# Expert gate/up weight streaming in the MoE tile loop: two parts per conditional load, with load semaphores and waits regrouped to match

A Trainium2 kernel in raw Bass, reviewed for correctness before it was run.

## The reference

~~~python
import math
import jax, jax.numpy as jnp
from jax import lax
import numpy as np
D_MODEL = 1024
BATCH = 1
SEQ = 128
DEPTH = 2
DEC_BATCH = 1
DEC_SEQ = 512
PAST_LEN = 128
GRID_W = 64
HEAD_DIM = 64
AXIS_DIM = HEAD_DIM // 2
GQA_HEADS = 8
GQA_KV_HEADS = 2
DIFF_HEADS = 4
FOURIER_GROUPS = 4
FOURIER_GROUP_DIM = 128
FOURIER_WIDTH = FOURIER_GROUPS * FOURIER_GROUP_DIM
GQA_WIDTH = GQA_HEADS * HEAD_DIM
GQA_KV_WIDTH = GQA_KV_HEADS * HEAD_DIM
DIFF_QK_WIDTH = DIFF_HEADS * 2 * HEAD_DIM
DIFF_V_WIDTH = DIFF_HEADS * 2 * HEAD_DIM
N_BRANCHES = 3
IN_WIDTH = (FOURIER_WIDTH + GQA_WIDTH + 2 * GQA_KV_WIDTH + 2 * DIFF_QK_WIDTH
            + DIFF_V_WIDTH + N_BRANCHES * D_MODEL)
N_EXPERTS = 16
N_EXPERT_GROUPS = 4
EXPERTS_PER_GROUP = N_EXPERTS // N_EXPERT_GROUPS
TOP_K = 2
D_EXPERT = 256
ROPE_THETA = 10000.0
Q_BLOCK = 128
EPS = 1e-6
kernel_name = 'hybrid_fourier_gqa_diffattn_moe_prefix_dit_step'
F32 = jnp.float32
def _split_points():
    sizes = (FOURIER_WIDTH, GQA_WIDTH, GQA_KV_WIDTH, GQA_KV_WIDTH,
             DIFF_QK_WIDTH, DIFF_QK_WIDTH, DIFF_V_WIDTH, N_BRANCHES * D_MODEL)
    pts, acc = [], 0
    for s in sizes[:-1]:
        acc += s
        pts.append(acc)
    return pts
def rms_norm(x, g):
    xf = x.astype(F32)
    y = xf * lax.rsqrt(jnp.mean(xf * xf, axis=-1, keepdims=True) + EPS)
    return (y * g.astype(F32)).astype(x.dtype)
def adaln(cond, w_mod_l, b_mod_l):
    m = jax.nn.silu(cond) @ w_mod_l + b_mod_l
    return jnp.split(m, 6, axis=-1)
def modulate(h, shift, scale):
    return h * (1 + scale[:, None, :]) + shift[:, None, :]
def axial_rope(n_tokens):
    rows = n_tokens // GRID_W
    row = jnp.repeat(jnp.arange(rows), GRID_W).astype(F32)
    col = jnp.tile(jnp.arange(GRID_W), rows).astype(F32)
    inv = ROPE_THETA ** (-(jnp.arange(AXIS_DIM // 2, dtype=F32) * 2.0 / AXIS_DIM))
    ang_r = row[:, None] * inv[None, :]
    ang_c = col[:, None] * inv[None, :]
    ang = jnp.concatenate([ang_r, ang_r, ang_c, ang_c], axis=-1)
    return jnp.cos(ang), jnp.sin(ang)
def _rotate_half_axial(x):
    x1, x2, x3, x4 = jnp.split(x, 4, axis=-1)
    return jnp.concatenate([-x2, x1, -x4, x3], axis=-1)
def apply_rope(x, cos, sin):
    shp = (1, x.shape[1]) + (1,) * (x.ndim - 3) + (HEAD_DIM,)
    xf = x.astype(F32)
    return (xf * cos.reshape(shp) + _rotate_half_axial(xf) * sin.reshape(shp)).astype(x.dtype)
def mixer_projections(h, w_in_l, q_norm_l, k_norm_l):
    B, N, _ = h.shape
    z = jnp.einsum('bnd,de->bne', h, w_in_l)
    u_f, q_g, k_g, v_g, q_d, k_d, v_d, gates = jnp.split(z, _split_points(), axis=-1)
    q_g = rms_norm(q_g.reshape(B, N, GQA_HEADS, HEAD_DIM), q_norm_l)
    k_g = rms_norm(k_g.reshape(B, N, GQA_KV_HEADS, HEAD_DIM), k_norm_l)
    v_g = v_g.reshape(B, N, GQA_KV_HEADS, HEAD_DIM)
    q_d = q_d.reshape(B, N, DIFF_HEADS, 2, HEAD_DIM)
    k_d = k_d.reshape(B, N, DIFF_HEADS, 2, HEAD_DIM)
    v_d = v_d.reshape(B, N, DIFF_HEADS, 2 * HEAD_DIM)
    return u_f, q_g, k_g, v_g, q_d, k_d, v_d, gates
def fourier_mix(u):
    B, N, _ = u.shape
    ug = u.astype(F32).reshape(B, N, FOURIER_GROUPS, FOURIER_GROUP_DIM)
    y = jnp.real(jnp.fft.fftn(ug, axes=(1, 3), norm='ortho'))
    return y.reshape(B, N, FOURIER_WIDTH).astype(u.dtype)
def gqa_attention(q, k, v):
    B, Nq, H, d = q.shape
    G = H // GQA_KV_HEADS
    nblk = Nq // Q_BLOCK
    qb = q.reshape(B, nblk, Q_BLOCK, GQA_KV_HEADS, G, d).transpose(1, 0, 2, 3, 4, 5)
    scale = d ** -0.5
    def one_block(qi):
        s = jnp.einsum('bqhgd,bkhd->bhgqk', qi, k, preferred_element_type=F32) * scale
        p = jax.nn.softmax(s, axis=-1)
        return jnp.einsum('bhgqk,bkhd->bqhgd', p.astype(v.dtype), v)
    o = lax.map(one_block, qb)
    return o.transpose(1, 0, 2, 3, 4, 5).reshape(B, Nq, H * d)
def diff_attention(q, k, v, lam_params, lambda_init, subln_g):
    B, Nq, H, _, d = q.shape
    lp = lam_params.astype(F32)
    lam = jnp.exp(jnp.sum(lp[0] * lp[1])) - jnp.exp(jnp.sum(lp[2] * lp[3])) + lambda_init
    nblk = Nq // Q_BLOCK
    qb = q.reshape(B, nblk, Q_BLOCK, H, 2, d).transpose(1, 0, 2, 3, 4, 5)
    scale = d ** -0.5
    def one_block(qi):
        s = jnp.einsum('bqhmd,bkhmd->bhmqk', qi, k, preferred_element_type=F32) * scale
        p = jax.nn.softmax(s, axis=-1)
        a = p[:, :, 0] - lam * p[:, :, 1]
        return jnp.einsum('bhqk,bkhe->bqhe', a.astype(v.dtype), v)
    o = lax.map(one_block, qb)
    o = o.transpose(1, 0, 2, 3, 4).reshape(B, Nq, H, 2 * d)
    o = rms_norm(o, subln_g) * (1.0 - lambda_init)
    return o.reshape(B, Nq, DIFF_V_WIDTH)
def merge_branches(u_f, o_g, o_d, gates, w_f, w_go, w_do, w_out):
    g_f, g_g, g_d = jnp.split(jax.nn.sigmoid(gates), N_BRANCHES, axis=-1)
    merged = (g_f * (fourier_mix(u_f) @ w_f)
              + g_g * (o_g @ w_go)
              + g_d * (o_d @ w_do))
    return merged @ w_out
def moe(h, w_router, router_bias, w_gate_l, w_up_l, w_down_l):
    B, N, D = h.shape
    t = h.reshape(B * N, D)
    scores = jax.nn.sigmoid((t @ w_router).astype(F32))
    sel = scores + router_bias.astype(F32)
    grp = sel.reshape(-1, N_EXPERT_GROUPS, EXPERTS_PER_GROUP)
    grp_score = lax.top_k(grp, TOP_K)[0].sum(-1)
    best = jnp.argmax(grp_score, axis=-1)
    in_best = jax.nn.one_hot(best, N_EXPERT_GROUPS, dtype=F32)[:, :, None] > 0
    masked = jnp.where(in_best, grp, -jnp.inf).reshape(-1, N_EXPERTS)
    _, idx = lax.top_k(masked, TOP_K)
    w = jnp.take_along_axis(scores, idx, axis=-1)
    w = w / jnp.sum(w, axis=-1, keepdims=True)
    combine = jnp.sum(jax.nn.one_hot(idx, N_EXPERTS, dtype=F32) * w[..., None], axis=1)
    gate = jnp.einsum('td,edf->tef', t, w_gate_l)
    up = jnp.einsum('td,edf->tef', t, w_up_l)
    act = jax.nn.silu(gate) * up * combine[..., None].astype(gate.dtype)
    return jnp.einsum('tef,efd->td', act, w_down_l).reshape(B, N, D)
def setup_inputs(seed: int = 0) -> dict:
    key = jax.random.key(seed)
    ks = jax.random.split(key, 32)
    D = D_MODEL
    def nrm(k, shape, scale):
        return jax.random.normal(k, shape, F32) * scale
    def gain(k, shape):
        return 1.0 + 0.02 * jax.random.normal(k, shape, F32)
    return {
        'x_prompt': nrm(ks[0], (BATCH, SEQ, D), 1.0),
        'x_sample': nrm(ks[1], (DEC_BATCH, DEC_SEQ, D), 1.0),
        'cache_gqa_k': nrm(ks[2], (DEC_BATCH, DEPTH, PAST_LEN, GQA_KV_HEADS, HEAD_DIM), 1.0),
        'cache_gqa_v': nrm(ks[3], (DEC_BATCH, DEPTH, PAST_LEN, GQA_KV_HEADS, HEAD_DIM), 1.0),
        'cache_diff_k': nrm(ks[4], (DEC_BATCH, DEPTH, PAST_LEN, DIFF_HEADS, 2, HEAD_DIM), 1.0),
        'cache_diff_v': nrm(ks[5], (DEC_BATCH, DEPTH, PAST_LEN, DIFF_HEADS, 2 * HEAD_DIM), 1.0),
        'c': nrm(ks[6], (DEC_BATCH, D), 1.0),
        'c_ctx': nrm(ks[7], (D,), 1.0),
        'norm1_g': gain(ks[8], (DEPTH, D)),
        'w_mod': nrm(ks[9], (DEPTH, D, 6 * D), 0.5 * D ** -0.5),
        'b_mod': nrm(ks[10], (DEPTH, 6 * D), 0.01),
        'w_in': nrm(ks[11], (DEPTH, D, IN_WIDTH), D ** -0.5),
        'gqa_q_norm': gain(ks[12], (DEPTH, HEAD_DIM)),
        'gqa_k_norm': gain(ks[13], (DEPTH, HEAD_DIM)),
        'diff_lambda': nrm(ks[14], (DEPTH, 4, HEAD_DIM), 0.1),
        'diff_subln_g': gain(ks[15], (DEPTH, 2 * HEAD_DIM)),
        'w_fourier': nrm(ks[16], (DEPTH, FOURIER_WIDTH, D), FOURIER_WIDTH ** -0.5),
        'w_gqa_o': nrm(ks[17], (DEPTH, GQA_WIDTH, D), GQA_WIDTH ** -0.5),
        'w_diff_o': nrm(ks[18], (DEPTH, DIFF_V_WIDTH, D), DIFF_V_WIDTH ** -0.5),
        'w_out': nrm(ks[19], (DEPTH, D, D), D ** -0.5),
        'norm2_g': gain(ks[20], (DEPTH, D)),
        'w_router': nrm(ks[21], (D, N_EXPERTS), D ** -0.5),
        'router_bias': nrm(ks[22], (N_EXPERTS,), 0.01),
        'w_e_gate': nrm(ks[23], (DEPTH, N_EXPERTS, D, D_EXPERT), D ** -0.5),
        'w_e_up': nrm(ks[24], (DEPTH, N_EXPERTS, D, D_EXPERT), D ** -0.5),
        'w_e_down': nrm(ks[25], (DEPTH, N_EXPERTS, D_EXPERT, D), D_EXPERT ** -0.5),
        'final_norm_g': gain(ks[26], (D,)),
    }
def reference(x_prompt, x_sample, cache_gqa_k, cache_gqa_v, cache_diff_k, cache_diff_v,
              c, c_ctx, norm1_g, w_mod, b_mod, w_in, gqa_q_norm, gqa_k_norm,
              diff_lambda, diff_subln_g, w_fourier, w_gqa_o, w_diff_o, w_out, norm2_g,
              w_router, router_bias, w_e_gate, w_e_up, w_e_down, final_norm_g):
    xp = x_prompt
    ks_g, vs_g, ks_d, vs_d = [], [], [], []
    for l in range(DEPTH):
        lambda_init = 0.8 - 0.6 * math.exp(-0.3 * l)
        sh1, sc1, g1, sh2, sc2, g2 = adaln(c_ctx[None, :], w_mod[l], b_mod[l])
        h = modulate(rms_norm(xp, norm1_g[l]), sh1, sc1)
        u_f, q_g, k_g, v_g, q_d, k_d, v_d, gates = mixer_projections(
            h, w_in[l], gqa_q_norm[l], gqa_k_norm[l])
        o_g = gqa_attention(q_g, k_g, v_g)
        o_d = diff_attention(q_d, k_d, v_d, diff_lambda[l], lambda_init, diff_subln_g[l])
        xp = xp + g1[:, None, :] * merge_branches(u_f, o_g, o_d, gates, w_fourier[l],
                                                  w_gqa_o[l], w_diff_o[l], w_out[l])
        h = modulate(rms_norm(xp, norm2_g[l]), sh2, sc2)
        xp = xp + g2[:, None, :] * moe(h, w_router, router_bias, w_e_gate[l], w_e_up[l], w_e_down[l])
        ks_g.append(k_g)
        vs_g.append(v_g)
        ks_d.append(k_d)
        vs_d.append(v_d)
    y_prompt = rms_norm(xp, final_norm_g)
    new_gqa_k = jnp.stack(ks_g, axis=1)
    new_gqa_v = jnp.stack(vs_g, axis=1)
    new_diff_k = jnp.stack(ks_d, axis=1)
    new_diff_v = jnp.stack(vs_d, axis=1)
    cos, sin = axial_rope(x_sample.shape[1])
    xs = x_sample
    for l in range(DEPTH):
        lambda_init = 0.8 - 0.6 * math.exp(-0.3 * l)
        sh1, sc1, g1, sh2, sc2, g2 = adaln(c, w_mod[l], b_mod[l])
        h = modulate(rms_norm(xs, norm1_g[l]), sh1, sc1)
        u_f, q_g, k_g, v_g, q_d, k_d, v_d, gates = mixer_projections(
            h, w_in[l], gqa_q_norm[l], gqa_k_norm[l])
        q_g = apply_rope(q_g, cos, sin)
        k_g = apply_rope(k_g, cos, sin)
        q_d = apply_rope(q_d, cos, sin)
        k_d = apply_rope(k_d, cos, sin)
        k_g = jnp.concatenate([cache_gqa_k[:, l].astype(k_g.dtype), k_g], axis=1)
        v_g = jnp.concatenate([cache_gqa_v[:, l].astype(v_g.dtype), v_g], axis=1)
        k_d = jnp.concatenate([cache_diff_k[:, l].astype(k_d.dtype), k_d], axis=1)
        v_d = jnp.concatenate([cache_diff_v[:, l].astype(v_d.dtype), v_d], axis=1)
        o_g = gqa_attention(q_g, k_g, v_g)
        o_d = diff_attention(q_d, k_d, v_d, diff_lambda[l], lambda_init, diff_subln_g[l])
        xs = xs + g1[:, None, :] * merge_branches(u_f, o_g, o_d, gates, w_fourier[l],
                                                  w_gqa_o[l], w_diff_o[l], w_out[l])
        h = modulate(rms_norm(xs, norm2_g[l]), sh2, sc2)
        xs = xs + g2[:, None, :] * moe(h, w_router, router_bias, w_e_gate[l], w_e_up[l], w_e_down[l])
    y_sample = rms_norm(xs, final_norm_g)
    return (y_prompt, y_sample, new_gqa_k, new_gqa_v, new_diff_k, new_diff_v)
_drawn_inputs = setup_inputs
def setup_inputs(seed=0):
    import zlib
    import numpy as np
    out = dict(_drawn_inputs(seed))
    spreads = {}
    factors = {'cache_gqa_k': 3.286,
     'norm1_g': 2.932,
     'gqa_q_norm': 8.0,
     'gqa_k_norm': 2.76,
     'diff_subln_g': 4.483,
     'final_norm_g': 7.798,
     'cache_diff_k': 8.0,
     'cache_diff_v': 8.0}
    for name, (base, spread) in spreads.items():
        noise = np.random.default_rng([zlib.crc32(name.encode()), seed]).standard_normal(out[name].shape)
        drawn = base * np.exp(spread * noise) if base else spread * noise
        out[name] = __import__('jax').numpy.asarray(drawn.astype(out[name].dtype))
    for name, factor in factors.items():
        out[name] = (out[name] * factor).astype(out[name].dtype)
    return out
~~~

## The kernel before

This version passed the check below.

Parts that the change does not touch are left out, as marked.

~~~python
from contextlib import ExitStack
import numpy as np
import itertools
import concourse.bass as bass
from concourse import mybir
F32 = mybir.dt.float32
F32R = mybir.dt.float32r
ALU = mybir.AluOpType
ACT = mybir.ActivationFunctionType
AX = mybir.AxisListType
P = 128
D = 1024
KD = D // P
DEPTH = 2
N_PROMPT, N_SAMPLE, N_PAST = 128, 512, 128
TOK = N_PROMPT + N_SAMPLE
TT = TOK // P
HALF = TOK // 2
KEYS = N_PAST + N_SAMPLE
HD = 64
QH, KVH, DH = 8, 2, 4
FG, FGD = 4, 128
BW = 512
IN_COLS = 2816
WC = 256
NE, NG, EPG = 16, 4, 4
DE = 256
EPS = 1e-6
NH = 3
CH_QG, CH_KVG, CH_QD, CH_KD, CH_VD, CH_GATE = 2, 4, 5, 7, 9, 11
N_WIN = CH_GATE
N_STREAM = N_WIN + 12 + 4
SCALE = HD ** -0.5
I32 = mybir.dt.int32
N_LISTS, SLOT = 4, 32
N_PARTS = 4
N_SLOTS = (2 * TOK + (SLOT - 1) * NE) // SLOT
N_TILES = -(-N_SLOTS // N_LISTS)
N_SLOTS = N_TILES * N_LISTS
SLOTS = N_SLOTS * SLOT
N_MORE = (TOK - 1) // SLOT
PER_LIST = NE // N_LISTS
VIRTUAL = 64
ROUTE_PARTS = (("more", N_MORE), ("sums", (NE + 2 * N_LISTS) * NE), ("base", NE + 2 * N_LISTS), ("cum", (2 * N_LISTS + 1) * 2 * N_LISTS),
               ("shift", N_LISTS), ("row_end", NE), ("slot_end", NE), ("slot_no", N_SLOTS), ("own", N_SLOTS), ("beyond", N_SLOTS),
               ("rank", SLOT))
ROUTE_W = sum(n for _, n in ROUTE_PARTS)
GROUP = 10
PAD = 2 * GROUP - 2
def build(nc, a, debug=None):
    names = set()
    with ExitStack() as ctx:
# ... lines 53 to 58 left out
        K = 1024
        x_T = at("x_T", [P, KD, TOK], 0)
        x_kept = nc.dram_tensor("x_kept", (P, KD * TOK), F32, kind="Internal").ap().rearrange("p (k t) -> p k t", k=KD)
# ... lines 62 to 66 left out
        cond_T = at("cond_T", [P, KD, 2], o + 1024)
        mod_T = [at(f"mod_T{i}", [P, 48, 2], off) for i, off in enumerate((o + 1088, o + 3072))]
        gain_T = at("gain_T", [P, 16], o + 1472)
        mul1 = at("mul1", [P, KD, 2], o + 1536)
# ... lines 71 to 83 left out
        Z = o + 3840
        Z = (Z + 63) // 64 * 64
        LIMIT = nc.sbuf_usable_end - base
        psum = ctx.enter_context(nc.psum_tensor("psum", [P, 8, 512], F32))
# ... lines 88 to 92 left out
        def sem(name):
            s = ctx.enter_context(nc.semaphore(name))
            sems.append(s)
            return s
        h_rows = nc.dram_tensor("h_rows", (SLOTS, D), F32, kind="Internal").ap()
        y_rows = nc.dram_tensor("y_rows", (SLOTS, D), F32, kind="Internal").ap()
# ... lines 99 to 106 left out
        def modulate_act(act, h, mul, shift, kc):
            act.wait_ge(n_t, kc + 1)
            for s, (c0, c1) in enumerate(((0, N_PROMPT), (N_PROMPT, TOK))):
                act.activation(h[:, kc % NH, c0:c1], h[:, kc % NH, c0:c1], ACT.Identity,
                               bias=shift[:, kc, s:s + 1], scale=mul[:, kc, s:s + 1]).then_inc(n_h, 1)
# ... lines 112 to 131 left out
        def mm_split(pe, out, st_hi, st_lo, mv_hi, mv_lo, start, stop):
            for n, (st, mv) in enumerate(((st_hi, mv_hi), (st_hi, mv_lo), (st_lo, mv_hi))):
                for q, dst in enumerate(out):
                    mm = pe.matmul(dst, st, mv[q], start=start and n == 0, stop=stop and n == 2)
            return mm
# ... lines 137 to 201 left out
        MC = 2 * D // 512
# ... lines 203 to 206 left out
        T = Z + 139 * K
# ... lines 208 to 224 left out
        M = Z
# ... lines 226 to 233 left out
        QG, QD = 4, 0
        k_T = at("k_T", [P, 6, KEYS + N_PROMPT], M + 30 * K)
        v_tok = at("v_tok", [P, 6, 640], M + 48 * K)
        R = M + 63 * K
        assert R + 25 * K <= LIMIT, (R + 25 * K, LIMIT)
        u_T = at("u_T", [P, FG, TOK], M + 10 * K)
        dft_tab = at("dft_tab", [P, 2, 2, 512], M + 20 * K)
# ... lines 241 to 246 left out
        rs_diag = at("rstd_diag", [P, TT, P], R + 10 * K)
        x_ss, x_std, x_rs = (at(f"x_{n}", [P, TT], R + 12 * K + 512 + 32 * i) for i, n in enumerate(("row_squares", "row_std", "row_rstd")))
        var_mix = at("var_mix", [P, TOK], R + 5 * K)
        rstd_mix = at("rstd_mix", [P, TOK], R + 7680)
# ... lines 251 to 264 left out
        prob = at("prob", [P, 6, KEYS], R)
        prob_T = [at(f"prob_T{i}", [P, 2, 5, P], off) for i, off in enumerate((Z, Z + 48 * K, Z + 8 * K))]
        od = at("od", [P, TT, DH, P], R + 15 * K)
        mg_hi = at("mg_hi", [P, KD, TOK], M + 20 * K, F32R)
# ... lines 269 to 271 left out
        N_KEPT = 2
        gate_raw = [at(f"gate_kept{g}", [P, TOK], Z + off) for g, off in enumerate((0, 2560))]
        gate_sig = [at(f"gate_kept_sigmoid{g}", [P, TOK], M + 55 * K + 2560 * g) for g in range(N_KEPT)]
        mg_t = at("mg_t", [P, TOK], M + 75 * K)
        branch_raw = (y_T[:, :, :], q_T[:, QG:QG + 4, :], q_T[:, QD:QD + 4, :])
        branch_hi = [at(f"branch_hi{b}", [P, 4, TOK], off, F32R) for b, off in enumerate((M + 30 * K, M + 30 * K, M))]
        branch_lo = [at(f"branch_lo{b}", [P, 4, TOK], off, F32R) for b, off in enumerate((M, M + 20 * K, M + 10 * K))]
        KH = KD // 2
        x_sums = [[at(f"h_sum{n}_{part}", [P, KH, HALF], off + 5 * K * i, F32R) for i, part in enumerate(("hi", "lo"))]
                  for n, off in ((1, 0), (2, 10 * K), (3, M + 40 * K))]
        x_sums_f = [[at(f"h_sum{n}_{part}_f32", [P, KH, HALF], off + 5 * K * i) for i, part in enumerate(("first", "second"))]
                    for n, off in ((1, 0), (2, 10 * K), (3, M + 40 * K))]
        h_hi_f, h_lo_f = at("h_hi_f32", [P, KD, TOK], 20 * K), at("h_lo_f32", [P, KD, TOK], 40 * K)
# ... lines 285 to 324 left out
        def units_of():
            units = [("u", g) for g in range(FG)]
            units += [("ab", 0), ("ab", 1)]
            for g in range(FG):
                units.append(("y", g))
                if g + 2 < FG:
                    units += [("ab", g + 2)]
            units.append(("kcache",))
            LAG = 3
            for i in range(len(rows) + LAG):
                if i < len(rows):
                    units.append(("z",) + rows[i])
                if LAG <= i < LAG + len(turned):
                    units.append(("x",) + turned[i - LAG])
            return units
        n_x = {r: n for n, r in enumerate(turned)}
        def is_gqa(c):
            return c < CH_QD
# ... lines 343 to 346 left out
        NA = len(att)
        N_REST = 4 * D // WC
        N_UNITS = N_REST + 6 * D // WC
        assert N_UNITS == NA and NA % GROUP == 0
        wm_rest = [at(f"wm_rest{i}", [P, KD, WC], Z + off * K) for i, off in enumerate((8, 16, 32))]
        def rest_columns(k):
            return (0, 2 * D + k * WC) if k < N_REST else (1, (k - N_REST) * WC)
        def group_parts(k0):
            split = min(max(N_REST - k0, 0), GROUP)
            return [(u0, u1) for u0, u1 in ((0, split), (split, GROUP)) if u1 > u0]
        def q_slice(i, m):
            kind, h, t = att[i]
            return q_T[HD * m:HD * m + HD, (QG if kind == "g" else QD) + h, t * P:(t + 1) * P]
        def k_slice(i, m, c0, c1):
            kind, h, t = att[i]
            return k_T[HD * m:HD * m + HD, h // 2 if kind == "g" else 2 + h, c0:c1]
        def key_tiles(t):
            return [5] if t == 0 else [0, 1, 2, 3, 4]
        def keys_of(i):
            return P * len(key_tiles(att[i][2]))
        AHEAD = {("z", CH_VD, 3): 0, ("z", CH_VD + 1, 0): 1, ("z", CH_VD + 1, 2): 2}
        late = units_of().index(("z", CH_VD, 3))
        def unit_pair(n):
            return pair(n) if n < late else pair(2 + n % 2)
        def unit_flat(n):
            return unit_pair(n).rearrange("p a b -> p (a b)")
        def prob_T_of(i, first):
            return prob_T[1 if i % 2 else 0 if first else 2]
        def scores_view(i, m):
            return flat(m)[:, 0:P] if att[i][2] == 0 else pair(m)[:, :, 0:HALF]
        def prob_of(i, m):
            return prob[:, 2 * (i % 3) + m, 0:keys_of(i)]
        first_step = att.index(("d", 0, 2))
        steps_to = list(itertools.accumulate(0 if i < first_step else 1 if r[2] == 0 else 2 for i, r in enumerate(att)))
        steps_to = [min(n, 2 * N_KEPT * KD) for n in steps_to]
        gate_steps = [n - m for n, m in zip(steps_to, [0] + steps_to)]
        assert steps_to[-1] == 2 * N_KEPT * KD
        def halves_done(i):
            return range((steps_to[i] - gate_steps[i]) // KD, steps_to[i] // KD)
        turned_probs = psum[:, 4:8, :].rearrange("p a b -> p (a b)")[:, 0:1792].rearrange("p (m w) -> p m w", m=2)
        xw_at = ((48, 52, 64, 68, 72, 76), (16, 20, 24, 28, 32, 36), (40, 44, 80, 84, 56, 60), (88, 92, 96, 100, 104, 108))
        xw = [[at(f"xw{q}_{c}", [P, D], Z + off * K) for c, off in enumerate(offs)] for q, offs in enumerate(xw_at)]
        hT = [at(f"h_T{i}", [P, KD, N_LISTS, SLOT], (20 + 4 * i) * K) for i in range(2)]
        h_sel = [at(f"h_sel{i}", [P, D], (28 + 4 * i) * K) for i in range(2)]
        aT = [at(f"act_T{i}", [P, 2, P], (36 + i) * K) for i in range(2)]
        act_x = [at(f"act_x{i}", [P, DE], (38 + i) * K) for i in range(2)]
        y_sel = [at(f"y_sel{i}", [P, D], (40 + 4 * i) * K) for i in range(2)]
        sig_x = at("sig_x", [P, DE], 48 * K)
        gated_x = at("gated_x", [P, DE], 49 * K)
        w_ab = at("combine_ab", [P, 2, TT], Z + 141 * K)
        pos_ab = at("rows_ab", [P, 2, TT], Z + 141 * K + 64, I32)
        slot_e = at("slot_expert", [P, N_LISTS, N_TILES], Z + 142 * K)
        slot_same = at("slot_same_expert", [P, N_LISTS, N_TILES], Z + 142 * K + 256)
        slot_f = at("slot_load", [P, N_LISTS, N_TILES], Z + 142 * K + 512)
        slot_i = at("slot_load_int", [P, N_LISTS, N_TILES], Z + 142 * K + 768, I32)
        before = at("before", [P, P], Z + 143 * K + 256)
        routes = at("route_consts", [P, ROUTE_W], Z + 112 * K)
        slot_ends = at("slot_ends", [P, N_SLOTS, NE - 1], Z + 117 * K)
        h_tok = at("h_tok", [P, TT, D], 40 * K)
        RT = Z + 129 * K
        sums = at("route_sums", [P, 3 * P], RT)
        lg = at("logits", [P, TT, NE], RT + 1536)
        rs2 = at("row_rstd", [P, TT], RT + 1856)
        rt_n = [0]
        def rt(name, n):
            rt_n[0] += 1
            return at(name, [P, n], RT + 2560 + 320 * (rt_n[0] - 1))
        sc = rt("rt_scores", TT * NE)
        sel = rt("rt_select", TT * NE)
        rank = rt("rt_rank", TT * NE)
        top2 = at("rt_top2", [P, (TT + 1) * NE], RT + 10592)
        tmp16 = rt("rt_tmp", TT * NE)
        comb = rt("rt_comb", TT * NE)
        slot = rt("rt_slot", TT * NE)
        grp = rt("rt_group", TT * NG)
        grank = rt("rt_grank", TT * NG)
# ... lines 423 to 431 left out
        def table(name, n):
            tb_n[0] += (4 * n + 31) // 32 * 32
            assert tb_n[0] <= 2560
            return at(name, [P, n], Z + 123 * K + 512 + tb_n[0] - (4 * n + 31) // 32 * 32)
        list_base = table("list_base", NE + 2 * N_LISTS)
# ... lines 437 to 452 left out
        mask_s = table("slot_is_over", N_SLOTS)
        own_c = table("slot_own_ends", N_SLOTS * (PER_LIST - 1))
        assert 2560 + 320 * 17 + 2560 <= 10592 and 11008 + 4 * P <= 12 * K and Z + 144 * K <= LIMIT
        y_ab = [at(f"y_ab{t}", [P, 2, D], (20 + 8 * t) * K if t < 4 else Z + 104 * K) for t in range(TT)]
        sq_e = [at(f"sq_e{i}", [P, KD, P], Z + (112 + 4 * i) * K) for i in range(2)]
# ... lines 458 to 462 left out
        TA = 3
# ... lines 464 to 466 left out
        sq_f = at("sq_f", [P, D], Z + 112 * K)
        f_ss, f_v, f_sd, f_rs = (at(f"final_{x}", [P, TT], Z + 126 * K + 32 * i) for i, x in enumerate(("ss", "var", "std", "rstd")))
        f_t, f_sc, f_e, f_last, f_g, f_s = (sem(x) for x in (
            "out_turned", "out_scaled", "out_gained", "out_last", "out_gain_loaded", "out_stored"))
# ... lines 471 to 487 left out
        def rstd_dve(dve, part, done):
            c0, c1 = parts[part]
            dve.wait_ge(done, 2)
            dve.reciprocal(rstd_mix[:, c0:c1], var_mix[:, c0:c1]).then_inc(done, 1)
        xw_ld = [sem(f"expert_gate_up_part{c}_loaded") for c in range(N_PARTS)]
        xd_ld = [sem(f"expert_down_half{h}_loaded") for h in range(2)]
        h_ld = [sem(f"h_sel_loaded{i}") for i in range(2)]
# ... lines 495 to 500 left out
        k_t, k_a, k_d, k_s, k_pa, k_pk = (sem(x) for x in ("x_gained_turned", "x_gained_kept", "h_tok_ready", "h_rows_written",
                                                           "first_rows_half_marked", "first_rows_marked"))
        x_th, x_hk, x_pt, x_sg, x_gt, x_ac, x_ta, x_ak, x_dn, x_y0, x_y1 = (sem(x) for x in (
            "h_sel_turned", "h_T_kept", "gate_up_part_done", "gate_sigmoid_x", "gate_gated", "act_ready", "act_turned",
            "act_T_kept", "down_ready", "y_sel_first_half", "y_sel_second_half"))
# ... lines 506 to 511 left out
        SUM_STEPS = 8
        LOGIT_STEPS = 4
        ROUTE_STEPS = 15
        ROW_STEPS = 42
        TAB_STEPS = 61
        for layer in range(DEPTH):
# ... lines 518 to 554 left out
            units = units_of()
            unit_no = {u: n for n, u in enumerate(units)}
            mods = mod_T[layer]
            shift1, gate1 = mods[:, 0:8, :], mods[:, 16:24, :]
            shift2, gate2 = mods[:, 24:32, :], mods[:, 40:48, :]
            with nc.Block() as block:
                @block.sync
                def _(sp):
# ... lines 563 to 645 left out
                    for n in range(12):
                        if n == 11:
                            sp.wait_ge(g_w, 7 * (12 - n0))
                            for i, (f0, f1) in enumerate(((0, 2), (2, KD))):
                                sp.dma_start(x_T[:, f0:f1, :], x_kept[:, f0:f1, :]).then_inc((x_moved, x_back)[i], 16)
                        stream(N_WIN + 3 + n)
# ... lines 652 to 658 left out
                def _(pool):
# ... lines 660 to 694 left out
                    add_up(f_2[1], f_2[1], f32(h_11[1]), ALU.subtract)
                    for n, s in enumerate((s_1, s_2)):
                        pool.wait_ge(a_hi, n + 1)
                        pool.tensor_tensor(s[1], (f_1, f_2)[n][1], f32(s[0]), ALU.subtract).then_inc(a_lo, 1)
# ... lines 699 to 702 left out
                    add_up(f_3[1], f_3[1], f_3[0], ALU.add)
                    assert n_step[0] == SUM_STEPS
                    pool.wait_ge(a_hi, 3)
                    pool.tensor_tensor(s_3[1], f_3[1], f32(s_3[0]), ALU.subtract).then_inc(a_lo, 1)
# ... lines 707 to 1352 left out
                def _(pe):
# ... lines 1354 to 1436 left out
                    def scores(i):
# ... lines 1438 to 1447 left out
                        mm.then_inc(t_s, 1)
                    for n, u in enumerate(units):
                        if n >= 4:
                            pe.wait_ge(s_free, n - 3 if n < late else n - 1)
# ... lines 1452 to 1517 left out
                    def values(i):
# ... lines 1519 to 1523 left out
                        if i >= 1:
                            pe.wait_ge(t_o, i)
                        for j, kt in enumerate(tiles):
                            st, sp_ = j == 0, j == len(tiles) - 1
                            if kind == "g":
# ... lines 1529 to 1660 left out
                        pe.wait_ge(s_rt, 16 * 3)
                    for f in range(KD):
                        i = N_WIN + 12 + f // 2
                        low_ready(pe, i)
                        if f == 1:
                            pe.wait_ge(g_sig, 24)
                            pe.wait_ge(g_pfree, 24)
                        if f >= 3:
                            pe.wait_ge(o_add, f - 2)
                        feature_major(pair(f % 3), i, f % 2, mg_hi, mg_lo, g_lo if f == 0 else None).then_inc(o_full, 1)
                        if f >= 1:
                            route_sums(f - 1)
                        if 1 <= f <= 4:
                            s, hf = divmod(f - 1, 2)
                            pe.wait_ge(c_dg, 1)
                            if f >= 2:
                                pe.wait_ge(c_kp, f - 1)
                            pe.matmul(psum[:, 7, :], ones[:, :], diag[:, s, 4 * hf:4 * hf + 4, :].rearrange("p k c -> p (k c)"),
                                      start=True, stop=True).then_inc(c_sh, 1)
                        if f == 5:
                            pe.wait_ge(c_sw, 2)
                            pe.wait_ge(c_kp, 4)
                            pe.matmul(psum[:, 7, 0:2 * NE], ones[:, :], swr[:, :, :].rearrange("p s e -> p (s e)"),
                                      start=True, stop=True).then_inc(c_sw, 1)
                    route_sums(KD - 1)
                @block.sync
                def _(sp):
                    w_exp = a["w_expert"][layer]
                    sp.wait_ge(o_full, 1)
                    sp.dma_start(before[:, :], a["c_before"]).then_inc(r_c, 16)
                    def list_load(s, q):
                        v = sp.value_load(slot_i[0:1, q, s:s + 1], min_val=0, max_val=2 * NE - 1)
                        return v % NE, v < NE
                    def load_part(c, q, expert, cond):
                        sp.dma_start(xw[q][c][:, :], w_exp[c, expert, :, :], cond=cond,
                                     bounds_check="skip_entire_dma").then_inc(xw_ld[c], 16)
                    def load_down(h, q, expert, cond):
                        sp.dma_start(xw[q][N_PARTS + h][:, :], w_exp[N_PARTS + h, expert, :, :], cond=cond,
                                     bounds_check="skip_entire_dma").then_inc(xd_ld[h], 16)
                    def first_down(q):
                        for h in range(2):
                            sp.dma_start(xw[q][N_PARTS + h][:, :], w_exp[N_PARTS + h, PER_LIST * q]).then_inc(xd_ld[h], 16)
                    def store_y(i, lists):
                        for q in lists:
                            sp.dma_start(y_tiles[i][q], y_sel[i % 2][list_rows(q), :]).then_inc(y_st[i % 2], 16)
                    sp.wait_ge(g_pfree, 24)
                    for c in range(N_PARTS):
                        sp.dma_start(xw[0][c][:, :], w_exp[c, 0]).then_inc(xw_ld[c], 16)
                    sp.wait_ge(o_full, KD)
                    sp.dma_start(routes[:, :], a["c_route"].partition_broadcast(P)).then_inc(r_c, 16)
                    low_ready(sp, N_STREAM - 1)
                    for c in range(N_PARTS):
                        for q in range(1, N_LISTS):
                            sp.dma_start(xw[q][c][:, :], w_exp[c, PER_LIST * q]).then_inc(xw_ld[c], 16)
                    for q in (0, 1, 3):
                        first_down(q)
                    sp.wait_ge(k_d, TT)
                    first_down(2)
                    sp.wait_ge(k_t, KD)
                    sp.wait_ge(k_s, 16 * 2 * TT)
                    for i in (1, 2):
                        sp.dma_start(h_sel[i % 2][:, :], h_tiles[i]).then_inc(h_ld[i % 2], 16)
                    sp.wait_ge(r_st, TAB_STEPS)
                    ahead_of = [list_load(1, q) for q in range(N_LISTS)]
                    now = None
                    for i in range(N_TILES):
                        nxt = []
                        if i + 1 < N_TILES:
                            for c in range(N_PARTS):
                                sp.wait_ge(x_pt, N_PARTS * i + c + 1)
                                for q in range(N_LISTS):
                                    load_part(c, q, *ahead_of[q])
                                if i + 2 < N_TILES:
                                    nxt.append(list_load(i + 2, c))
                        if i >= 1:
                            for h in range(2):
                                sp.wait_ge(x_dn, 2 * i - 1 + h)
                                for q in range(N_LISTS):
                                    load_down(h, q, *now[q])
                        now, ahead_of = ahead_of, nxt
                    if not last:
                        w_in = a["w_in"][layer + 1].rearrange("(k p) n -> p k n", p=P)
                        for c in range(2):
                            sp.dma_start(raw[c][:, :, :], w_in[:, :, c * WC:(c + 1) * WC]).then_inc(nx_ld[c], 16)
                    if last:
                        sp.dma_start(fin_bc[:, :], a["final_norm_g"].partition_broadcast(P)).then_inc(f_g, 16)
                    sp.wait_ge(x_y0, N_TILES)
                    sp.wait_ge(x_y1, N_TILES)
                    store_y(N_TILES - 1, (2, 3))
                    if last:
                        for t in range(TT):
                            if t < TT - 1:
                                sp.wait_ge(f_e, t + 1)
                            else:
                                sp.wait_ge(f_last, 1)
                            dst = a["y_prompt"][0] if t == 0 else a["y_sample"][0, (t - 1) * P:t * P, :]
                            sp.dma_start(dst, y_tok[:, t, :]).then_inc(f_s, 16)
                        sp.wait_ge(f_s, 16 * TT)
                @block.gpsimd
                def _(pool):
                    pool.wait_ge(r_st, ROW_STEPS)
                    if first:
                        pool.wait_ge(s_rows0, 16 * 5)
                    for t in range(TT):
                        pool.wait_ge(k_d, t + 1)
                        for s in range(2):
                            pool.indirect_dma_start(
# ... lines 1768 to 1785 left out
                def _(act):
                    def keep_h(i):
                        act.wait_ge(x_th, i + 1)
                        if i >= 2:
                            act.wait_ge(x_pt, N_PARTS * (i - 1))
                        act.activation(hT[i % 2][:, :, :, :], flat(1).rearrange("p (k r q) -> p k q r", k=KD, q=N_LISTS),
                                       ACT.Copy).then_inc(x_hk, 1)
                    def sigmoid(i):
                        act.wait_ge(x_pt, N_PARTS * (i + 1))
                        if i >= 1:
                            act.wait_ge(x_ac, i)
# ... lines 1797 to 1883 left out
                def _(dve):
# ... lines 1885 to 1912 left out
                    step(dve.tensor_tensor(lg[:, :, :], lg[:, :, :], crow[:, :, :], ALU.add))
                    assert n_st[0] == LOGIT_STEPS
                    dve.wait_ge(r_n2, 4)
                    e3 = lambda x: x[:, 0:TT * NE].rearrange("p (t e) -> p t e", e=NE)
# ... lines 1917 to 1923 left out
                    step(dve.scalar_tensor_tensor(out=g3(top2), in0=g3(rank), scalar=1.5,
                                                  in1=gbest[:, :].unsqueeze(2).to_broadcast([P, TT * NG, 4]), op0=ALU.is_lt, op1=ALU.mult))
                    assert n_st[0] == ROUTE_STEPS
                    step(dve.memset(list_a[:, 0:1], 0.0))
                    dve.wait_ge(r_c, 32)
# ... lines 1929 to 1955 left out
                    step(dve.tensor_tensor(e3(tmp16), e3(slot), rc["row_end"].unsqueeze(1).to_broadcast([P, TT, NE]), ALU.is_gt))
                    t_q = tmp16[:, :].rearrange("p (t q j) -> p t q j", q=N_LISTS, j=PER_LIST)
                    step(dve.tensor_tensor(t_q, t_q, list_w[:, :].unsqueeze(1).unsqueeze(3).to_broadcast([P, TT, N_LISTS, PER_LIST]), ALU.mult))
                    step(dve.tensor_tensor(slot[:, :], slot[:, :], tmp16[:, :], ALU.add))
                    step(dve.tensor_tensor(slot[:, :], slot[:, :], top2[:, 0:TT * NE], ALU.mult))
# ... lines 1961 to 1974 left out
                    step(dve.tensor_copy(pos_ab[:, :, :].rearrange("p s t -> p (s t)"), place_s[:, :]))
                    assert n_st[0] == ROW_STEPS, n_st[0]
                    dve.wait_ge(k_a, KD)
                    finish_rows(0)
                    first_of = lambda x: x.rearrange("p (t q j) -> p t q j", q=N_LISTS, j=PER_LIST)[:, :, :, 0]
                    keys = key_q[:, :].rearrange("p (t q) -> p t q", q=N_LISTS)
                    dve.scalar_tensor_tensor(out=keys, in0=first_of(rk), scalar=1.0, in1=first_of(top2[:, 0:TT * NE]),
# ... lines 1982 to 1990 left out
                    own_ends = own_c[:, :].rearrange("p (q s j) -> p q s j", q=N_LISTS, s=N_TILES)
                    step(dve.tensor_tensor(own_ends, exp_end[:, :].rearrange("p (q j) -> p q j", j=PER_LIST)[:, :, 0:PER_LIST - 1].unsqueeze(2)
                                           .to_broadcast([P, N_LISTS, N_TILES, PER_LIST - 1]),
                                           lists3(rc["slot_no"]).unsqueeze(3).to_broadcast([P, N_LISTS, N_TILES, PER_LIST - 1]), ALU.is_le))
                    step(dve.tensor_reduce(lists3(own_n[:, :]), own_ends, AX.X, ALU.add))
                    step(dve.tensor_tensor(own_n[:, :], own_n[:, :], rc["own"], ALU.add))
                    step(dve.tensor_tensor(exp_over[:, :], exp_end[:, :], rc["slot_end"], ALU.subtract))
                    over_q = exp_over[:, :].rearrange("p (q j) -> p q j", j=PER_LIST)
                    step(dve.scalar_tensor_tensor(out=over_q, in0=over_q, scalar=0.0, in1=over_c.unsqueeze(2).to_broadcast([P, N_LISTS, PER_LIST]),
                                                  op0=ALU.max, op1=ALU.add))
                    step(dve.tensor_tensor(lists3(over_s[:, :]), lists3(rc["beyond"]), by_list(list_d[:, :]), ALU.subtract))
# ... lines 2002 to 2014 left out
                    step(dve.tensor_copy(slot_i[:, :, 1:N_TILES], slot_f[:, :, 1:N_TILES]))
                    assert n_st[0] == TAB_STEPS, n_st[0]
                    step(dve.tensor_tensor(tmp16[:, :], top2[:, 0:TT * NE], sc[:, :], ALU.mult))
                    step(dve.tensor_reduce(wsum[:, :], e3(tmp16), AX.X, ALU.add))
# ... lines 2019 to 2077 left out
                    else:
                        nxt = mod_T[layer + 1]
                        dve.scalar_tensor_tensor(
                            out=mul1[:, :, :], in0=nxt[:, 8:16, :], scalar=1.0,
                            in1=gain_T[:, 0:8].unsqueeze(2).to_broadcast([P, KD, 2]), op0=ALU.add, op1=ALU.mult)
                        dve.wait_ge(e_sum, TA)
# ... lines 2084 to 2086 left out
                def _(pe):
                    def turn_gained(f):
                        if f >= 2:
                            pe.wait_ge(k_a, f - 1)
                        for t in range(TT):
                            mm = pe.transpose(flat(2 - 2 * (f % 2))[:, t * P:(t + 1) * P], xm[:, f, t * P:(t + 1) * P], ident[:, :])
                        mm.then_inc(k_t, 1)
                    turn_gained(0)
                    pe.wait_ge(r_n2, 1)
                    for j in range(2):
                        pe.transpose(psum[:, 3, j * P:(j + 1) * P], sums[:, j * P:(j + 1) * P], ident[:, :])
                    pe.transpose(psum[:, 3, 2 * P:2 * P + 64], sums[0:64, 2 * P:3 * P], ident[0:64, 0:64]).then_inc(r_n2, 1)
                    for f in range(1, 6):
                        turn_gained(f)
                    pe.wait_ge(r_c, 32)
                    pe.wait_ge(r_st, ROUTE_STEPS)
                    pe.matmul(psum[:, 2, 0:(TT + 1) * NE], before[:, :], top2[:, :], start=True, stop=False)
                    for m in range(1, TT + 1):
                        mm = pe.matmul(psum[:, 2, m * NE:(TT + 1) * NE], ones[:, :], top2[:, 0:(TT + 1 - m) * NE],
                                       start=False, stop=(m == TT))
                    mm.then_inc(r_rk, 1)
                    for f in range(6, KD):
                        turn_gained(f)
                    def turn_h(i):
                        pe.wait_ge(h_ld[i % 2], 16 * ((i + 1) // 2))
                        pe.wait_ge(x_hk, i)
                        for kc in range(KD):
                            mm = pe.transpose(flat(1)[:, kc * P:(kc + 1) * P], h_sel[i % 2][:, kc * P:(kc + 1) * P], ident[:, :])
                        mm.then_inc(x_th, 1)
                    def gate_up(i):
                        pe.wait_ge(x_hk, i + 1)
                        if i >= 2:
                            pe.wait_ge(x_ac, i - 1)
                        for kc in range(KD):
                            c, k = divmod(kc, KD // N_PARTS)
                            if k == 0:
                                pe.wait_ge(xw_ld[c], 16 * N_LISTS * (i + 1))
                            for q in range(N_LISTS):
                                mm = pe.matmul(psum[list_rows(q), i % 2, :], hT[i % 2][:, kc, q, :], xw[q][c][:, k * 512:(k + 1) * 512],
                                               start=(kc == 0), stop=(kc == KD - 1))
                            if k == KD // N_PARTS - 1:
                                mm.then_inc(x_pt, 1)
                    def down(i):
                        pe.wait_ge(x_ak, i + 1)
                        for hf in range(2):
                            pe.wait_ge(xd_ld[hf], 16 * N_LISTS * (i + 1))
                            if i >= 1:
                                pe.wait_ge(x_y1 if hf else x_y0, i)
                            for j in range(2):
                                for q in range(N_LISTS):
                                    mm = pe.matmul(psum[list_rows(q), 5 + hf, :], aT[i % 2][:, j, list_rows(q)], xw[q][N_PARTS + hf][:, j * 512:(j + 1) * 512],
                                                   start=(j == 0), stop=(j == 1))
                            mm.then_inc(x_dn, 1)
                    def turn_act(i):
                        pe.wait_ge(x_ac, i + 1)
                        if i >= 1:
                            pe.wait_ge(x_ak, i)
                        for j in range(2):
                            mm = pe.transpose(psum[:, 4, j * P:(j + 1) * P], act_x[i % 2][:, j * P:(j + 1) * P], ident[:, :])
                        mm.then_inc(x_ta, 1)
                    for t in range(TT):
                        pe.wait_ge(k_d, t + 1)
                        pe.wait_ge(k_pk, t + 1)
                        for l in range(KD):
                            mm = pe.matmul(flat(1)[:, l * P:(l + 1) * P], h_tok[:, t, l * P:(l + 1) * P], pick[:, t, :],
                                           start=(t == 0 and l % 4 == 0), stop=(t == TT - 1 and l % 4 == 3))
                    mm.then_inc(x_th, 1)
                    for i in range(N_TILES):
                        if i >= 1:
                            turn_act(i - 1)
# ... lines 2157 to 2195 left out
def constants():
# ... lines 2197 to 2203 left out
    k = np.arange(N_SLOTS)
    of, q4 = e // PER_LIST, np.arange(N_LISTS)
    same = of[:, None] == of[None, :]
    in_list = (of[None, :] == q4[:, None]) * 1.0
# ... lines 2208 to 2211 left out
    route = {"more": np.arange(1, N_MORE + 1) * SLOT + 0.5,
             "sums": np.concatenate([same & (e[None, :] < e[:, None]), in_list, -in_list]),
             "base": np.concatenate([e % PER_LIST + N_TILES * of, np.full(N_LISTS, PER_LIST - N_TILES), np.full(N_LISTS, N_TILES - PER_LIST)]),
             "cum": cum, "shift": SLOT * (VIRTUAL - N_TILES * (q4 + 1)), "row_end": SLOT * N_TILES * (of + 1) - 0.5,
             "slot_end": N_TILES * (of + 1), "slot_no": k, "own": PER_LIST * (k // N_TILES), "beyond": k % N_TILES - N_TILES,
             "rank": np.arange(1, SLOT + 1)}
    c["c_route"] = np.concatenate([np.asarray(route[n], f).ravel() for n, _ in ROUTE_PARTS]).astype(f)
# ... lines 2219 to 2245 left out
INS = ["x_prompt", "x_sample", "cache_gqa_k", "cache_gqa_v", "cache_diff_k", "cache_diff_v", "c", "c_ctx",
       "norm1_g", "w_mod", "b_mod", "w_in", "gqa_q_norm", "gqa_k_norm", "diff_lambda", "diff_subln_g",
       "w_fourier", "w_gqa_o", "w_diff_o", "w_out", "norm2_g", "w_router", "router_bias", "final_norm_g"]
OUTS = [("y_prompt", (1, N_PROMPT, D)), ("y_sample", (1, N_SAMPLE, D)),
        ("new_gqa_k", (1, DEPTH, N_PROMPT, KVH, HD)), ("new_gqa_v", (1, DEPTH, N_PROMPT, KVH, HD)),
        ("new_diff_k", (1, DEPTH, N_PROMPT, DH, 2, HD)), ("new_diff_v", (1, DEPTH, N_PROMPT, DH, 2 * HD))]
def expert_parts(gate, up, down):
    gate_up = np.stack([w.reshape(DEPTH, NE, P, KD, DE) for w in (gate, up)], axis=4)
    parts = gate_up.reshape(DEPTH, NE, P, N_PARTS, D).transpose(0, 3, 1, 2, 4)
    rows = down.reshape(DEPTH, NE, P, 2, 2, D // 2).transpose(0, 4, 1, 2, 3, 5)
    return np.ascontiguousarray(np.concatenate([parts, rows.reshape(DEPTH, 2, NE, P, D)], axis=1))
def kernel(**inputs):
# ... lines 2258 to 2263 left out
    aps = {n: nc.dram_tensor(n, v.shape, F32, kind="ExternalInput").ap() for n, v in arrays.items()}
    for n, shape in OUTS:
        aps[n] = nc.dram_tensor(n, shape, F32, kind="ExternalOutput").ap()
# ... lines 2267 to 2270 left out
~~~

## The change

In the expert tile loop the sync engine issued sixteen conditional gate/up weight loads per tile, one for each of four parts and four lists. The change joins neighbouring parts, so that one conditional DMA fills two parts of a list through a `[P, 2, D]` view over the same SBUF bytes and eight loads remain. The first tile's static loads stay one per part but count on the semaphore of their pair. The tensor engine then waits twice per tile instead of four times, and the slot values for the tile after next are read two at a time.

~~~diff
--- before.py
+++ after.py
@@ -385,8 +385,10 @@
             return range((steps_to[i] - gate_steps[i]) // KD, steps_to[i] // KD)
         turned_probs = psum[:, 4:8, :].rearrange("p a b -> p (a b)")[:, 0:1792].rearrange("p (m w) -> p m w", m=2)
         xw_at = ((48, 52, 64, 68, 72, 76), (16, 20, 24, 28, 32, 36), (40, 44, 80, 84, 56, 60), (88, 92, 96, 100, 104, 108))
         xw = [[at(f"xw{q}_{c}", [P, D], Z + off * K) for c, off in enumerate(offs)] for q, offs in enumerate(xw_at)]
+        assert all(offs[c + 1] == offs[c] + 4 for offs in xw_at for c in (0, 2))
+        xw_two = [[at(f"xw{q}_parts{c}", [P, 2, D], Z + offs[2 * c] * K) for c in range(2)] for q, offs in enumerate(xw_at)]
         hT = [at(f"h_T{i}", [P, KD, N_LISTS, SLOT], (20 + 4 * i) * K) for i in range(2)]
         h_sel = [at(f"h_sel{i}", [P, D], (28 + 4 * i) * K) for i in range(2)]
         aT = [at(f"act_T{i}", [P, 2, P], (36 + i) * K) for i in range(2)]
         act_x = [at(f"act_x{i}", [P, DE], (38 + i) * K) for i in range(2)]
@@ -1690,10 +1692,10 @@
                     sp.dma_start(before[:, :], a["c_before"]).then_inc(r_c, 16)
                     def list_load(s, q):
                         v = sp.value_load(slot_i[0:1, q, s:s + 1], min_val=0, max_val=2 * NE - 1)
                         return v % NE, v < NE
-                    def load_part(c, q, expert, cond):
-                        sp.dma_start(xw[q][c][:, :], w_exp[c, expert, :, :], cond=cond,
+                    def load_two(c, q, expert, cond):
+                        sp.dma_start(xw_two[q][c][:, :, :], w_exp[2 * c:2 * c + 2, expert, :, :].rearrange("c p d -> p c d"), cond=cond,
                                      bounds_check="skip_entire_dma").then_inc(xw_ld[c], 16)
                     def load_down(h, q, expert, cond):
                         sp.dma_start(xw[q][N_PARTS + h][:, :], w_exp[N_PARTS + h, expert, :, :], cond=cond,
                                      bounds_check="skip_entire_dma").then_inc(xd_ld[h], 16)
@@ -1704,15 +1706,15 @@
                         for q in lists:
                             sp.dma_start(y_tiles[i][q], y_sel[i % 2][list_rows(q), :]).then_inc(y_st[i % 2], 16)
                     sp.wait_ge(g_pfree, 24)
                     for c in range(N_PARTS):
-                        sp.dma_start(xw[0][c][:, :], w_exp[c, 0]).then_inc(xw_ld[c], 16)
+                        sp.dma_start(xw[0][c][:, :], w_exp[c, 0]).then_inc(xw_ld[c // 2], 16)
                     sp.wait_ge(o_full, KD)
                     sp.dma_start(routes[:, :], a["c_route"].partition_broadcast(P)).then_inc(r_c, 16)
                     low_ready(sp, N_STREAM - 1)
                     for c in range(N_PARTS):
                         for q in range(1, N_LISTS):
-                            sp.dma_start(xw[q][c][:, :], w_exp[c, PER_LIST * q]).then_inc(xw_ld[c], 16)
+                            sp.dma_start(xw[q][c][:, :], w_exp[c, PER_LIST * q]).then_inc(xw_ld[c // 2], 16)
                     for q in (0, 1, 3):
                         first_down(q)
                     sp.wait_ge(k_d, TT)
                     first_down(2)
@@ -1725,14 +1727,14 @@
                     now = None
                     for i in range(N_TILES):
                         nxt = []
                         if i + 1 < N_TILES:
-                            for c in range(N_PARTS):
-                                sp.wait_ge(x_pt, N_PARTS * i + c + 1)
+                            for c in range(2):
+                                sp.wait_ge(x_pt, N_PARTS * i + 2 * c + 2)
                                 for q in range(N_LISTS):
-                                    load_part(c, q, *ahead_of[q])
+                                    load_two(c, q, *ahead_of[q])
                                 if i + 2 < N_TILES:
-                                    nxt.append(list_load(i + 2, c))
+                                    nxt += [list_load(i + 2, q) for q in (2 * c, 2 * c + 1)]
                         if i >= 1:
                             for h in range(2):
                                 sp.wait_ge(x_dn, 2 * i - 1 + h)
                                 for q in range(N_LISTS):
@@ -2118,10 +2120,10 @@
                         if i >= 2:
                             pe.wait_ge(x_ac, i - 1)
                         for kc in range(KD):
                             c, k = divmod(kc, KD // N_PARTS)
-                            if k == 0:
-                                pe.wait_ge(xw_ld[c], 16 * N_LISTS * (i + 1))
+                            if k == 0 and c % 2 == 0:
+                                pe.wait_ge(xw_ld[c // 2], 16 * N_LISTS * (i + 2))
                             for q in range(N_LISTS):
                                 mm = pe.matmul(psum[list_rows(q), i % 2, :], hT[i % 2][:, kc, q, :], xw[q][c][:, k * 512:(k + 1) * 512],
                                                start=(kc == 0), stop=(kc == KD - 1))
                             if k == KD // N_PARTS - 1:
~~~

## The check

The check is the build for the chip, then a run in the instruction-level simulator with its race detector on. The run must end, and the outputs must be finite and agree with the reference within bounds. The ways it can end:

A. it passes
B. a data race: two accesses to the same memory (SBUF, PSUM or DRAM) that nothing orders, a PSUM bank conflict among them
C. a semaphore race: a wait that different increments can meet, or an increment or clear that is not ordered with a wait and can change what the wait sees
D. deadlock or hang: instructions wait on each other for ever, whether the build finds the cycle, the simulator stops, or the run times out
E. NaN or inf turns up in an output or on the way
F. wrong values: finite, but they differ from the reference by more than the check allows
G. a read of memory that was never written or still holds another tile's data, or an access out of bounds
H. the build refuses the kernel: no space, an operand or instruction that the hardware rules do not allow, or a check of the builder such as low-precision accumulation
I. the chip stops the program with an error

## The review, before the run

**Load counts against waits (highest risk).** The scheme is asymmetric. Tile 0 arrives as single parts and later tiles arrive as pairs.
- Tile 0 gives each of `xw_ld[0]` and `xw_ld[1]` 2 parts × 4 lists × 16 = 128.
- Each later tile adds 4 lists × 16 = 64 through `load_two`.
- After tile i's loads the total is 128 + 64·i = 64·(i + 2), which is exactly `16 * N_LISTS * (i + 2)`.
- With `N_TILES` = 14, the final wait is 64·15 = 960 and the final count is 960.
- `xw_ld[2]` and `xw_ld[3]` are no longer incremented, and no shown code waits on them.

**Can other increments satisfy a wait?** Loads of tile i+1 on `xw_ld[0]` are issued only after `x_pt >= 4i + 2`. The tensor engine reaches that count after passing its own wait for tile i at `kc == 0`. Loads on `xw_ld[1]` follow `x_pt >= 4i + 4`, after the wait at `kc == 4`. The tile 0 wait needs all eight DMAs, so no partial mix meets it.

**Buffer reuse in flight.** `xw_two[q][c]` overwrites parts 2c and 2c+1. The guard `sp.wait_ge(x_pt, N_PARTS * i + 2 * c + 2)` is met when the matmul closing part 2c+1 of tile i completes, and matmuls complete in order. Every part is now written no earlier than before: parts 0 and 2 later, parts 1 and 3 at the same count. Other data living in those bytes is therefore no worse protected.

**Wait placement in `gate_up`.** Here `KD // N_PARTS` is 2, so `k == 0 and c % 2 == 0` selects kc = 0 and kc = 4. These cover parts 0–1 and 2–3 before their first reads.

**Addresses.** The pairs start at 48/64, 16/24, 40/80 and 88/96 KiB past `Z`. The second part sits 4 KiB on in each case, and `D` fp32 elements are 4 KiB. The new assert states this. List 2's gap between 44 and 80 falls between pairs, so no view crosses it.

**Source layout.** `w_exp` is `[6, NE, P, D]`. The slice `w_exp[2 * c:2 * c + 2, expert, :, :]` is `[2, P, D]`, and the rearrange gives `[P, 2, D]` to match the destination. Destination row c' holds part 2c + c', as the matmul expects through `xw`. The partition dimension is first on the SBUF side and the last dimension is contiguous. The source part step is 16·128·1024 elements. The outer dimension stays 128, so the engine split is not narrowed.

**Slot values.** `nxt` receives q = 0, 1 and then 2, 3, so `ahead_of[q]` keeps its order. Peak live values at `load_down` are 4 + 4 + 4, as before. A skipped load skips both parts of one expert together, which agrees with one condition per list and tile.

**Deadlock.** Sync's last `x_pt` wait in an iteration is 4i + 4, unchanged. The earlier one moves from 4i + 1 to 4i + 2, for which the tensor engine needs no gate/up loads beyond those of tile i. Those were issued in the previous iteration. `load_down` waits are untouched. After the loop the highest observed `x_pt` is still 4·(`N_TILES` − 1), so the next layer's `raw` loads have the same ordering.

**Uninitialised reads and numerics.** The same bytes reach the same matmuls in the same accumulation order. Banks and start/stop flags do not change.

**Least trust.** The conditional, register-indexed DMA with `bounds_check="skip_entire_dma"` now has a three-dimensional source rearranged after dynamic indexing. The builder could refuse that shape, or its bounds check could misjudge the extent. By the numbers, the largest access is part 2c+1 ≤ 3 and expert ≤ 15, well inside the tensor. Plain three-dimensional loads such as `raw[c][:, :, :]` already build on this queue. A smaller doubt is a wait on `xw_ld` in lines not shown.

Chances: A 90%, B 1.5%, C 1.5%, D 2%, E 0.5%, F 1%, G 1%, H 2%, I 0.5%.

Forecast: A.

## The result

The version read memory that it had not written, or went out of bounds.

~~~text
RuntimeError: Attempt to read data for sbuf tensor xw1_0_193 (id: 150) accessed memory that's potentially conflicting with
  - xw1_parts0_213 (line 58, 
~~~

## The repair

A later version passed the same check. Against the failing version:

~~~diff
--- before.py
+++ after.py
@@ -379,21 +379,22 @@
         first_step = att.index(("d", 0, 2))
         steps_to = list(itertools.accumulate(0 if i < first_step else 1 if r[2] == 0 else 2 for i, r in enumerate(att)))
         steps_to = [min(n, 2 * N_KEPT * KD) for n in steps_to]
         gate_steps = [n - m for n, m in zip(steps_to, [0] + steps_to)]
         assert steps_to[-1] == 2 * N_KEPT * KD
         def halves_done(i):
             return range((steps_to[i] - gate_steps[i]) // KD, steps_to[i] // KD)
         turned_probs = psum[:, 4:8, :].rearrange("p a b -> p (a b)")[:, 0:1792].rearrange("p (m w) -> p m w", m=2)
         xw_at = ((48, 52, 64, 68, 72, 76), (16, 20, 24, 28, 32, 36), (40, 44, 80, 84, 56, 60), (88, 92, 96, 100, 104, 108))
-        xw = [[at(f"xw{q}_{c}", [P, D], Z + off * K) for c, off in enumerate(offs)] for q, offs in enumerate(xw_at)]
         assert all(offs[c + 1] == offs[c] + 4 for offs in xw_at for c in (0, 2))
         xw_two = [[at(f"xw{q}_parts{c}", [P, 2, D], Z + offs[2 * c] * K) for c in range(2)] for q, offs in enumerate(xw_at)]
+        xw = [[xw_two[q][c // 2][:, c % 2, :] if c < N_PARTS else at(f"xw{q}_{c}", [P, D], Z + off * K) for c, off in enumerate(offs)]
+              for q, offs in enumerate(xw_at)]
         hT = [at(f"h_T{i}", [P, KD, N_LISTS, SLOT], (20 + 4 * i) * K) for i in range(2)]
         h_sel = [at(f"h_sel{i}", [P, D], (28 + 4 * i) * K) for i in range(2)]
         aT = [at(f"act_T{i}", [P, 2, P], (36 + i) * K) for i in range(2)]
         act_x = [at(f"act_x{i}", [P, DE], (38 + i) * K) for i in range(2)]
         y_sel = [at(f"y_sel{i}", [P, D], (40 + 4 * i) * K) for i in range(2)]
         sig_x = at("sig_x", [P, DE], 48 * K)
         gated_x = at("gated_x", [P, DE], 49 * K)
         w_ab = at("combine_ab", [P, 2, TT], Z + 141 * K)
         pos_ab = at("rows_ab", [P, 2, TT], Z + 141 * K + 64, I32)
~~~

## Why

**The fault.** The change declares the same SBUF bytes twice and writes through one name while reading through the other. `xw` still makes one tensor per part: `at(f"xw{q}_{c}", [P, D], Z + off * K)`. The new line makes a second set on top: `at(f"xw{q}_parts{c}", [P, 2, D], Z + offs[2 * c] * K)`. For list 1, `xw1_parts0` starts at `Z` + 16 KiB and covers 8 KiB. `xw1_0` and `xw1_1` are the 4 KiB pieces at 16 and 20 KiB. The addresses agree exactly, but they belong to two different tensors.

**Order of events.**
- Tile 0 is safe. Its loads write `xw[q][c][:, :]` and its matmuls read `xw[q][c]`, which is one name.
- `load_two` for tile 1 waits for `x_pt >= 2` on its first pair. It then writes `xw_two[q][c][:, :, :]`. From then on the bytes belong to `xw1_parts0`, if list 1's condition lets the load run.
- For tile 1 the tensor engine waits for 16·4·3 = 192 on `xw_ld[0]`. The count reaches it: 128 from the static loads plus 64. The matmul then reads `xw[q][c][:, k * 512:(k + 1) * 512]`, still the old tensor.
- The simulator refuses this matmul's read of bytes that belong to another tensor. The message says so: the read is for `xw1_0_193`, and the conflict is with `xw1_parts0_213`.

So the earliest possible failing read is in tile 1, at `kc` = 0. The semaphores are not at fault in this account. The wait has been met and the new weights have landed when the read is refused.

The loop takes `q` = 0 before `q` = 1, yet the message names list 1. That fits a skipped load for list 0, which would leave its bytes with `xw0_0`. The slot values are not shown, so this is a guess.

**The repair.** It removes the separate tensors for parts 0 to 3. `xw[q][c]` becomes `xw_two[q][c // 2][:, c % 2, :]` when `c < N_PARTS`. The single-part loads of tile 0, `load_two` and the matmul then all go through one tensor, and the bytes have one owner throughout the tile loop. The down halves (`c` of 4 and 5) keep their own `at(...)`, since nothing writes them as a pair.

The assert and the `xw_two` line are unchanged. They now stand ahead of `xw` because `xw` uses `xw_two`. No load, wait, count or address is touched, and this version passed. The rest of the change (joined loads, regrouped semaphores, waits at `i + 2`) therefore stands as written.

This is a cure of what the simulator objected to, and no check is switched off. It changes no byte moved.

**Not settled.** The message is cut off after `(line 58, `. It gives no instruction, tile or layer.

## On a chip

Most likely only the checker objects. The Trainium skill's page "SBUF — State Buffer" describes an engine operand as a start address with steps and counts, so a tensor's name should not reach the chip, and the code gives both names the same bytes behind the same semaphore waits. No run on a chip is shown.

## The review in hindsight

The review proved that the addresses agree ("the second part sits 4 KiB on in each case") and then closed the matter with "The same bytes reach the same matmuls in the same accumulation order." That assumed that equal bytes are enough for the check. It noted that the matmul reads through `xw[q][c]`, but it never asked whether that read is allowed after a write through another tensor.

Two lines side by side show the fault. `load_two` writes `xw_two[q][c][:, :, :]` and `gate_up` reads `xw[q][c][:, k * 512:(k + 1) * 512]`. Each comes from its own `at(...)` call with its own name.

The passing kernel gave a hint as well. It overlays `x_sums` and `x_sums_f`, and the shown lines use separate names that appear to be the raw sums (`f_3[1]`) and the split ones (`f32(s_3[0])`), though the definitions of `f_3` and `s_3` are left out. If so, an overlay there is not treated as one interchangeable buffer.

The semaphore arithmetic, the wait placement and the source layout held, as the repaired version kept them and passed. The least trust went to the DMA's shape, which the repair also left alone. Case G got 1%.

## What to carry to other kernels

When a change adds a second view of an existing buffer, check that every write and every later read go through the same declared tensor. Matching offsets do not make two declarations one buffer for a checker that tracks who owns the bytes. Declare the widest tensor once and take the narrower pieces as slices of it. Trace the first trip on which the new view has written and the old name reads: an earlier trip that uses one name throughout proves nothing about that one.
